# A change to a kernel

A Trainium2 kernel in Tile. Each change is traced through the code before it is run; then its result is given, and at the end why.

## The inputs

From the reference program:

~~~python
D_MODEL = 1024
BATCH = 1
SEQ = 512
DEPTH = 2
DA_HEADS = 4
DA_QK_DIM = 64
DA_V_DIM = 2 * DA_QK_DIM
RET_HEADS = 4
RET_QK_DIM = 64
RET_V_DIM = 64
RET_CHUNK = 128
SC_WIDTH = 256
SC_GROUPS = 4
CONV_W = 3
D_FF = 2816
REL_BUCKETS = 32
REL_MAX_DIST = 128
ROPE_THETA = 10000.0
Q_BLOCK = 128
EPS = 1e-6
N_BRANCH = 3
DA_QK_W = DA_HEADS * 2 * DA_QK_DIM
DA_V_W = DA_HEADS * DA_V_DIM
RET_QK_W = RET_HEADS * RET_QK_DIM
RET_V_W = RET_HEADS * RET_V_DIM
IN_SPLITS = (DA_QK_W, DA_QK_W, DA_V_W,
             RET_QK_W, RET_QK_W, RET_V_W, RET_V_W,
             SC_WIDTH, SC_WIDTH, SC_WIDTH,
             N_BRANCH * D_MODEL)
IN_WIDTH = 2 * DA_QK_W + DA_V_W + 2 * RET_QK_W + 2 * RET_V_W + 3 * SC_WIDTH + N_BRANCH * D_MODEL
kernel_name = "hybrid_gated_diffattn_retention_shortconv"
_drawn_inputs = setup_inputs
def setup_inputs(seed: int = 0) -> dict:
    key = jax.random.key(seed)
    ks = jax.random.split(key, 24)
    f32 = jnp.float32
    nrm = lambda k, shape, s: jax.random.normal(k, shape, f32) * s
    gain = lambda k, shape: 1.0 + 0.05 * jax.random.normal(k, shape, f32)
    return {
        "x": nrm(ks[0], (BATCH, SEQ, D_MODEL), 1.0),
        "rel_bias": nrm(ks[1], (REL_BUCKETS, DA_HEADS), 0.5),
        "norm_mix_g": gain(ks[2], (DEPTH, D_MODEL)),
        "w_in": nrm(ks[3], (DEPTH, D_MODEL, IN_WIDTH), D_MODEL ** -0.5),
        "b_gate": nrm(ks[4], (DEPTH, N_BRANCH * D_MODEL), 0.02),
        "da_q_norm_g": gain(ks[5], (DEPTH, DA_QK_DIM)),
        "da_k_norm_g": gain(ks[6], (DEPTH, DA_QK_DIM)),
        "da_lambda": nrm(ks[7], (DEPTH, 4, DA_QK_DIM), 0.1),
        "da_subln_g": gain(ks[8], (DEPTH, DA_V_DIM)),
        "ret_norm_g": gain(ks[9], (DEPTH, RET_V_DIM)),
        "sc_conv_w": nrm(ks[10], (DEPTH, CONV_W, SC_WIDTH), CONV_W ** -0.5),
        "sc_conv_b": nrm(ks[11], (DEPTH, SC_WIDTH), 0.02),
        "w_branch_da": nrm(ks[12], (DEPTH, DA_V_W, D_MODEL), DA_V_W ** -0.5),
        "w_branch_ret": nrm(ks[13], (DEPTH, RET_V_W, D_MODEL), RET_V_W ** -0.5),
        "w_branch_sc": nrm(ks[14], (DEPTH, SC_WIDTH, D_MODEL), SC_WIDTH ** -0.5),
        "w_out": nrm(ks[15], (DEPTH, D_MODEL, D_MODEL), 0.5 * D_MODEL ** -0.5),
        "norm_ffn_g": gain(ks[16], (DEPTH, D_MODEL)),
        "w_ffn_in": nrm(ks[17], (DEPTH, D_MODEL, 2 * D_FF), D_MODEL ** -0.5),
        "ffn_conv_w": nrm(ks[18], (DEPTH, CONV_W, D_FF), CONV_W ** -0.5),
        "ffn_conv_b": nrm(ks[19], (DEPTH, D_FF), 0.02),
        "w_ffn_out": nrm(ks[20], (DEPTH, D_FF, D_MODEL), 0.5 * D_FF ** -0.5),
    }
def setup_inputs(seed=0):
    import zlib
    import numpy as np
    out = dict(_drawn_inputs(seed))
    spreads = {}
    factors = {'b_gate': 8.0,
     'da_q_norm_g': 3.538,
     'da_k_norm_g': 3.935,
     'da_subln_g': 3.94,
     'ret_norm_g': 4.405,
     'sc_conv_b': 7.136,
     'ffn_conv_b': 7.273}
    for name, (base, spread) in spreads.items():
        noise = np.random.default_rng([zlib.crc32(name.encode()), seed]).standard_normal(out[name].shape)
        drawn = base * np.exp(spread * noise) if base else spread * noise
        out[name] = __import__('jax').numpy.asarray(drawn.astype(out[name].dtype))
    for name, factor in factors.items():
        out[name] = (out[name] * factor).astype(out[name].dtype)
    return out
~~~

## The kernel

This version passes the check below.

~~~python
import math
from contextlib import ExitStack
import numpy as np
import concourse.bass as bass
import concourse.tile as tile
from concourse import mybir
from concourse.masks import make_identity
from concourse._compat import with_exitstack
F32 = mybir.dt.float32
F32R = mybir.dt.float32r
I32 = mybir.dt.int32
AF = mybir.ActivationFunctionType
ALU = mybir.AluOpType
AX = mybir.AxisListType
PSUM = bass.MemoryType.PSUM
DRAM = bass.MemoryType.DRAM
P = 128
D = 1024
S = 512
DEPTH = 2
KT = D // P
ST = S // P
H = 4
DFF = 2816
FT = DFF // P
GROUPS = (8, 7, 7)
BUCKETS = 32
MAX_DIST = 128
EPS = 1e-6
BIG = 1.0e30
NTU = 30
STATS = 2
SOME = 5
COVER = 3.9
DONE = object()
HL = 3
G_MIX, G_FFN, B_GATE, G_Q, G_K, G_SUB, G_RET = 0, 8, 16, 40, 41, 42, 43
SC_W, SC_B, FF_W, FF_B, NPAR = 44, 50, 52, 118, 140
@with_exitstack
def trunk(ctx, tc, xT, wr, wh, wt, wda, wret, wsc, wo, wf, w2, par, lamp, relb, onehot, mask, rope, gtab, out):
    nc = tc.nc
    V, A, G, T = nc.vector, nc.scalar, nc.gpsimd, nc.tensor
    cp = ctx.enter_context(tc.tile_pool(name="cp", bufs=1))
    wp = ctx.enter_context(tc.tile_pool(name="wp", bufs=3))
    tp = ctx.enter_context(tc.tile_pool(name="tp", bufs=1))
    sp = ctx.enter_context(tc.tile_pool(name="sp", bufs=4))
    pm = ctx.enter_context(tc.tile_pool(name="pm", bufs=4, space=PSUM))
    pa = ctx.enter_context(tc.tile_pool(name="pa", bufs=4, space=PSUM))
    dr = ctx.enter_context(tc.tile_pool(name="dr", bufs=1, space=DRAM))
    def temp(name, w=S):
        return tp.tile([P, w], F32, tag="s", name=name, bufs=7, padded_shape=[P, S])
    def gslot(name):
        return tp.tile([P, S], F32, tag="g", name=name, bufs=10)
    def pairN(name):
        return tp.tile([P, 2, S], F32R, tag="N", name=name, bufs=10)
    def pairA(name, w=S):
        return tp.tile([P, 2, w], F32R, tag="aT", name=name, bufs=2, padded_shape=[P, 2, S])
    def wide(name, dt=F32R):
        return tp.tile([P, ST, 256], dt, tag="N", name=name, bufs=10)
    def run(steps):
        for _ in steps:
            pass
    def weave(first, second):
        due = 0.0
        for _ in first:
            due += COVER
            while due > 0.0:
                cost = next(second, None)
                if cost is None:
                    break
                due -= cost
        run(second)
    def staggered(tasks):
        t = 0
        while tasks:
            live = []
            for start, task in tasks:
                if start <= t and next(task, DONE) is DONE:
                    continue
                live.append((start, task))
            tasks = live
            t += 1
            yield
    def small(n, name):
        return sp.tile([P, n], F32, tag=f"s{n}", name=name, bufs=8)
    def main(name):
        return pm.tile([P, S], F32, tag="main", name=name)
    def aux(name):
        return pa.tile([P, S], F32, tag="aux", name=name)
    def weights(src, name):
        n = src.shape[1]
        with tc.high_priority():
            raw = wp.tile([P, n], F32, tag="raw", bufs=2, name="raw_" + name, padded_shape=[P, D])
            nc.sync.dma_start(raw, src)
            tag, bufs = ("", HL) if 2 * n > D else ("b", 2)
            hi, lo = [
                wp.tile([P, n], F32R, tag=t + tag, name=f"{t}_{name}", padded_shape=[P, D if n > D // 2 else D // 2], bufs=bufs)
                for t in ("hi", "lo")
            ]
            A.copy(hi, raw)
            V.tensor_tensor(lo, raw, hi.bitcast(F32), ALU.subtract)
        return hi, lo
    def mm3(o, a, b, start, stop):
        T.matmul(o, a[0], b[0], start=start, stop=False)
        T.matmul(o, a[0], b[1], start=False, stop=False)
        T.matmul(o, a[1], b[0], start=False, stop=stop)
    def split(src, hi, lo, g=None):
        if g is None:
            A.copy(hi, src)
            V.tensor_tensor(lo, src, hi.bitcast(F32), ALU.subtract)
        else:
            A.activation(hi, src, AF.Copy, scale=g)
            V.scalar_tensor_tensor(lo, src, g, hi.bitcast(F32), ALU.mult, ALU.subtract)
        return hi, lo
    def split2(src, t, g=None):
        n = src.shape[-1]
        return split(src, t[:, 0, :n], t[:, 1, :n], g)
    ident = cp.tile([P, P], F32, name="ident")
    make_identity(nc, ident)
    ones = cp.tile([P, P], F32, name="ones")
    G.memset(ones, 1.0)
    warm = cp.tile([P, 1], F32, name="warm")
    A.activation(warm, ones[:, 0:1], AF.Tanh)
    pars = []
    for l in range(DEPTH):
        p_ = cp.tile([P, NPAR], F32, name=f"par{l}")
        with tc.high_priority():
            nc.sync.dma_start(p_, par[l])
        pars.append(p_)
    x = [cp.tile([P, S], F32, name=f"x{k}") for k in range(KT)]
    def load_x(k):
        with tc.high_priority():
            nc.sync.dma_start(x[k], xT[:, k])
    rope_t = cp.tile([P, 2, ST, 64], F32, name="rope_t")
    gtab_t = cp.tile([P, ST, 8], F32, name="gtab_t")
    mask_t = cp.tile([P, P], F32, name="mask_t")
    bias_t = cp.tile([P, H, S], F32, name="bias_t")
    def constants():
        nc.sync.dma_start(gtab_t, gtab)
        nc.sync.dma_start(rope_t, rope)
        nc.sync.dma_start(mask_t, mask)
    def biases():
        rb = cp.tile([BUCKETS + 1, H], F32, name="rb")
        V.memset(rb[BUCKETS : BUCKETS + 1], -BIG)
        G.dma_start(rb[:BUCKETS], relb)
        line = dr.tile([H, 640], F32, name="line")
        for a, b in ((0, 512), (512, 640)):
            oh = temp(f"oh{a}", b - a)[: BUCKETS + 1]
            G.dma_start(oh, onehot[:, a:b])
            ps = aux(f"psb{a}")
            T.matmul(ps[:H, : b - a], rb, oh, start=True, stop=True)
            row = temp(f"line{a}", b - a)[:H]
            V.tensor_copy(row, ps[:H, : b - a])
            G.dma_start(line[:, a:b], row)
        skew = dr.tile([H, P * 640], F32, name="skew")
        G.dma_start(skew.rearrange("h (p n) -> h p n", n=640), line.unsqueeze(1).broadcast_to([H, P, 640]))
        src = skew[:, 127 : 127 + 639 * P].rearrange("h (p n) -> p h n", n=639)
        G.dma_start(bias_t, src[:, :, :S])
    pads = [cp.tile([P, S + 2], F32, name=f"pad{i}") for i in range(2)]
    for t in pads:
        G.memset(t[:, 0:2], 0.0)
    state = cp.tile([P, 2, ST - 1, P], F32R, name="state")
    G.memset(state.bitcast(F32), 0.0)
    qz = [cp.tile([P, ST, 2, P], F32R, name=f"qz{a}") for a in range(2)]
    for t in qz:
        G.memset(t.bitcast(F32), 0.0)
    def rsqrt(f, v, n, name):
        t = sp.tile([P, n], F32, tag=f"nt{n}", name=f"nt{name}", bufs=2)
        V.tensor_scalar(t.bitcast(I32), v.bitcast(I32), 1, None, ALU.logical_shift_right)
        V.tensor_scalar(f.bitcast(I32), t.bitcast(I32), -1.0, float(0x5F3759DF), ALU.mult, ALU.add)
        for _ in range(3):
            V.scalar_tensor_tensor(t, f, -0.5, f, ALU.mult, ALU.mult)
            V.tensor_tensor(t, t, v, ALU.mult)
            V.scalar_tensor_tensor(f, t, 1.5, f, ALU.add, ALU.mult)
    def split_x(l, which, name, k):
        hi = cp.tile([P, S], F32R, tag=f"xh{k}", name=f"xh{k}_{name}")
        lo = cp.tile([P, S], F32R, tag=f"xl{k}", name=f"xl{k}_{name}")
        return split(x[k], hi, lo, pars[l][:, which + k : which + k + 1])
    def norm_x(name):
        ss = temp(f"ss{name}")
        A.activation(ss, x[0], AF.Square)
        for k in range(1, KT):
            sq = temp(f"sq{k}{name}")
            A.activation(sq, x[k], AF.Square)
            V.tensor_tensor(ss, ss, sq, ALU.add)
        ps = aux(f"pss{name}")
        for st in range(ST):
            T.matmul(ps[:, st : st + 1], ss[:, st * P : (st + 1) * P], ones[:, 0:1], start=True, stop=True)
        ms = small(4, f"ms{name}")
        V.tensor_scalar(ms, ps[:, 0:4], 1.0 / D, EPS, ALU.mult, ALU.add)
        r = sp.tile([P, 4], F32, tag="r", name=f"r{name}", bufs=2)
        rsqrt(r, ms, 4, name)
        diag = temp(f"diag{name}")
        for st in range(ST):
            V.tensor_scalar(diag[:, st * P : (st + 1) * P], ident, r[:, st : st + 1], None, ALU.mult)
        pr = aux(f"pr{name}")
        T.matmul(pr, ones, diag, start=True, stop=True)
        rB = sp.tile([P, S], F32, tag="rB", name=f"rB{name}", bufs=1)
        A.copy(rB, pr)
        return r, rB
    def project(xg, ps, w):
        for k, xk in enumerate(xg):
            sl = slice(k * P, (k + 1) * P)
            mm3(ps, (w[0][:, sl], w[1][:, sl]), xk, k == 0, k == len(xg) - 1)
    def rms_cols(sq, n, scale, name):
        ms = small(n, f"ms{name}")
        V.tensor_reduce(ms, sq, AX.X, ALU.add)
        s = scale if isinstance(scale, float) else scale
        V.tensor_scalar(ms, ms, s, EPS, ALU.mult, ALU.add)
        f = small(n, f"f{name}")
        rsqrt(f, ms, n, name)
        return f
    def transposes(src, name):
        ps = aux(name)
        for st in range(ST):
            T.transpose(ps[:, st * P : (st + 1) * P], src(st), ident)
        return ps
    def conv(dst, padt, wcol, bcol):
        A.activation(dst, padt[:, 2 : S + 2], AF.Identity, bias=bcol, scale=wcol(2))
        V.scalar_tensor_tensor(dst, padt[:, 1 : S + 1], wcol(1), dst, ALU.mult, ALU.add)
        V.scalar_tensor_tensor(dst, padt[:, 0:S], wcol(0), dst, ALU.mult, ALU.add)
    def layer(l):
        pt = pars[l]
        L = f"L{l}"
        lam_init = 0.8 - 0.6 * math.exp(-0.3 * l)
        xg = []
        if l:
            xg = [split_x(l, G_MIX, f"m{L}", k) for k in range(KT)]
        def natural(src, w, name, evacuate):
            ps = [main(f"pn{name}{st}")[:, :w] for st in range(ST)]
            for u in range(4):
                new = range(len(xg), min(KT, (2, 4, KT, KT)[u]))
                for k in new:
                    load_x(k)
                hi, lo = weights(src[u], f"n{name}{u}")
                with tc.high_priority():
                    for k in new:
                        xg.append(split_x(l, G_MIX, f"m{L}", k))
                for st in range(ST):
                    cols = slice(st * P, (st + 1) * P)
                    for j in range(2):
                        k = 2 * u + j
                        sl = slice(j * w, (j + 1) * w)
                        mm3(
                            ps[st],
                            (xg[k][0][:, cols], xg[k][1][:, cols]),
                            (hi[:, sl], lo[:, sl]),
                            k == 0,
                            k == KT - 1,
                        )
                    if u == 3:
                        evacuate(st, ps[st])
                yield w / 100.0
        rr = []
        g8 = lambda t: t.rearrange("p (g d) -> p g d", d=64)
        def evacuate_rqk(st, ps):
            pre = temp(f"pre{st}{L}")
            V.tensor_tensor(g8(pre), g8(ps), rret[:, st].unsqueeze(2).broadcast_to([P, 8, 64]), ALU.mult)
            t = gslot(f"rr{st}{L}")
            tb = temp(f"tb{st}{L}")
            cs = rope_t[:, 0, st].unsqueeze(1).broadcast_to([P, 8, 64])
            sn = rope_t[:, 1, st].unsqueeze(1).broadcast_to([P, 8, 64])
            V.tensor_tensor(g8(t), g8(pre), cs, ALU.mult)
            V.tensor_tensor(g8(tb)[:, :, 0:32], g8(pre)[:, :, 32:64], sn[:, :, 0:32], ALU.mult)
            V.tensor_tensor(g8(tb)[:, :, 32:64], g8(pre)[:, :, 0:32], sn[:, :, 32:64], ALU.mult)
            V.tensor_tensor(t, t, tb, ALU.add)
            rr.append(t)
        first = natural(wr[l, 0], S, f"rqk{L}", evacuate_rqk)
        for _ in range(STATS):
            next(first)
        if not l:
            for _ in range(3 - STATS):
                next(first)
            constants()
        r, rB = norm_x(f"m{L}")
        r2 = small(4, f"r2{L}")
        V.tensor_tensor(r2, r, r, ALU.mult)
        V.tensor_scalar(r2, r2, 1.0 / 64, None, ALU.mult)
        rh = small(4, f"rh{L}")
        V.tensor_scalar(rh, r, 0.5, None, ALU.mult)
        rqk = sp.tile([P, ST, 2, 2], F32, tag="rqk", name=f"rqk{L}", bufs=2)
        rb_ = r.unsqueeze(2).broadcast_to([P, ST, 2])
        V.tensor_scalar(rqk[:, :, 0], rb_, -0.125, None, ALU.mult)
        V.tensor_scalar(rqk[:, :, 1], rb_, 1.0, None, ALU.mult)
        rret = sp.tile([P, ST, 8], F32, tag="rret", name=f"rret{L}", bufs=2)
        V.tensor_tensor(rret, gtab_t, r.unsqueeze(2).broadcast_to([P, ST, 8]), ALU.mult)
        run(first)
        if not l:
            biases()
        lpt = temp(f"lam{L}", 256).rearrange("p (a d) -> p a d", d=64)
        G.dma_start(lpt, lamp[l].partition_broadcast(P))
        lp = temp(f"lp{L}", 128).rearrange("p (a d) -> p a d", a=2)
        V.tensor_tensor(lp, lpt[:, 0::2], lpt[:, 1::2], ALU.mult)
        ls = small(2, f"ls{L}")
        V.tensor_reduce(ls, lp, AX.X, ALU.add)
        A.activation(ls, ls, AF.Exp)
        nlam = sp.tile([P, 1], F32, tag="nlam", name=f"nlam{L}", bufs=2)
        V.tensor_tensor(nlam, ls[:, 1:2], ls[:, 0:1], ALU.subtract)
        V.tensor_scalar(nlam, nlam, -lam_init, None, ALU.add)
        rv = [pairN(f"rv{b}{L}").rearrange("p a (s e) -> p a s e", s=2) for b in range(2)]
        sg = wide(f"sg{L}", F32)
        def evacuate_rvg(st, ps):
            A.activation(sg[:, st], ps[:, 256:512], AF.Tanh, scale=rh[:, st : st + 1])
            split(ps[:, 0:256], rv[st // 2][:, 0, st % 2], rv[st // 2][:, 1, st % 2], r[:, st : st + 1])
            V.scalar_tensor_tensor(sg[:, st], sg[:, st], 1.0, ps[:, 256:512], ALU.add, ALU.mult)
        run(natural(wr[l, 1], S, f"rvg{L}", evacuate_rvg))
        qkv = [None] * H
        def head_chunk(h):
            nat = wide(f"nat{h}{L}", F32)
            v = pairN(f"v{h}{L}")
            ms = small(16, f"msqk{h}{L}")
            def evacuate(st, ps):
                sl = slice(st * P, (st + 1) * P)
                A.copy(nat[:, st], ps[:, 0:256])
                A.activation(ps[:, 0:256], ps[:, 0:256], AF.Square)
                split(ps[:, 256:384], v[:, 0, sl], v[:, 1, sl], r[:, st : st + 1])
                V.tensor_reduce(ms[:, 4 * st : 4 * st + 4], g8(ps[:, 0:256]), AX.X, ALU.add)
            qkv[h] = nat, v
            yield from natural(wh[l, h], 384, f"h{h}{L}", evacuate)
            m4 = ms.rearrange("p (s g) -> p s g", g=4)
            V.tensor_tensor(m4, m4, r2.unsqueeze(2).broadcast_to([P, ST, 4]), ALU.mult)
            V.tensor_scalar(ms, ms, EPS, None, ALU.add)
            f = small(16, f"fqk{h}{L}")
            rsqrt(f, ms, 16, f"qk{h}{L}")
            yield 0.5
            V.tensor_tensor(f, f, rqk.rearrange("p s a b -> p (s a b)"), ALU.mult)
            n4 = nat.rearrange("p s (g d) -> p (s g) d", d=64)
            V.tensor_tensor(n4, n4, f.unsqueeze(2).broadcast_to([P, 16, 64]), ALU.mult)
        om = [None] * KT
        def attention(h):
            while not ready[h]:
                next(rest)
            nat, v = qkv[h]
            qk = []
            for n, gc in ((0, G_Q), (1, G_K)):
                ps = transposes(lambda st: nat[:, st, n * P : (n + 1) * P], f"pt{n}{h}{L}")
                qk.append(split2(ps, pairN(f"qk{n}{h}{L}"), pt[:, gc : gc + 1]))
            q, k = qk
            yield
            yield
            o = sp.tile([P, S], F32, tag="o", name=f"o{h}{L}", bufs=2)
            zs = sp.tile([P, 4], F32, tag="zs", name=f"zs{h}{L}", bufs=2)
            ms = sp.tile([P, 4], F32, tag="mso", name=f"mso{h}{L}", bufs=2)
            st_ = [{} for _ in range(ST)]
            def scores(i):
                W = (i + 1) * P
                nm = f"{h}{i}{L}"
                qs = slice(i * P, (i + 1) * P)
                z = small(2, f"z{nm}")
                e = []
                for m in range(2):
                    rows = slice(m * 64, (m + 1) * 64)
                    pS = aux(f"pS{m}{nm}")
                    mm3(pS[:, :W], (q[0][rows, qs], q[1][rows, qs]), (k[0][rows, :W], k[1][rows, :W]), True, True)
                    s_ = temp(f"s{m}{nm}", W)
                    mn = small(1, f"mn{m}{nm}")
                    V.tensor_tensor_reduce(s_, pS[:, :W], bias_t[:, h, S - W : S], 1.0, 3.0e38, ALU.add, ALU.min, mn)
                    A.activation(s_, s_, AF.Exp, bias=mn, scale=-1.0, accum_out=z[:, m : m + 1])
                    e.append(s_)
                st_[i].update(z=z, e=e)
            def combine(i):
                z, e = st_[i]["z"], st_[i]["e"]
                c = small(2, f"c{h}{i}{L}")
                V.reciprocal(c, z)
                V.tensor_copy(zs[:, i : i + 1], c[:, 0:1])
                V.scalar_tensor_tensor(c[:, 1:2], c[:, 1:2], nlam, z[:, 0:1], ALU.mult, ALU.mult)
                V.scalar_tensor_tensor(e[0], e[1], c[:, 1:2], e[0], ALU.mult, ALU.add)
            def turn(i):
                W = (i + 1) * P
                e = st_[i]["e"]
                pT = aux(f"pT{h}{i}{L}")
                for J in range(i + 1):
                    T.transpose(pT[:, J * P : (J + 1) * P], e[0][:, J * P : (J + 1) * P], ident)
                st_[i]["a"] = split2(pT[:, :W], pairA(f"aT{h}{i}{L}"))
            def values(i):
                if i % 2 == 0:
                    st_[0]["po"] = aux(f"po{i}{h}{L}").rearrange("p (i a e) -> p i a e", i=2, a=2)
                oi = st_[0]["po"][:, i % 2]
                ah, al = st_[i]["a"]
                qs = slice(i * P, (i + 1) * P)
                for J in range(i + 1):
                    js = slice(J * P, (J + 1) * P)
                    T.matmul(oi, ah[:, js], v[:, :, js], start=J == 0, stop=False)
                    T.matmul(oi[:, 0], al[:, js], v[:, 0, js], start=False, stop=J == i)
                A.copy(o[:, qs], oi[:, 0])
                V.tensor_tensor(o[:, qs], o[:, qs], oi[:, 1], ALU.add)
                A.activation(oi[:, 0], o[:, qs], AF.Square, scale=zs[:, i : i + 1], accum_out=ms[:, i : i + 1])
            for t in range(ST + 1):
                if t < ST:
                    scores(t)
                if t:
                    turn(t - 1)
                yield
                if t < ST:
                    combine(t)
                if t:
                    values(t - 1)
                yield
            V.tensor_scalar(ms, ms, 1.0 / P, EPS, ALU.mult, ALU.add)
            f = small(4, f"fo{h}{L}")
            rsqrt(f, ms, 4, f"o{h}{L}")
            V.scalar_tensor_tensor(f, f, 1.0 - lam_init, zs, ALU.mult, ALU.mult)
            V.tensor_tensor(
                o.rearrange("p (g d) -> p g d", d=P),
                o.rearrange("p (g d) -> p g d", d=P),
                f.unsqueeze(2).broadcast_to([P, 4, P]),
                ALU.mult,
            )
            yield
            yield
            ps = transposes(lambda st: o[:, st * P : (st + 1) * P], f"pto{h}{L}")
            om[h] = split2(ps, pairN(f"om{h}{L}"), pt[:, G_SUB : G_SUB + 1])
            yield
        kn = (wide(f"knh{L}"), wide(f"knl{L}"))
        def retention(p):
            if p == 0:
                for st in range(ST):
                    split(rr[st][:, 256:512], kn[0][:, st], kn[1][:, st])
            rT = []
            for c in (p, 2 + p):
                ps = transposes(lambda st: rr[st][:, c * P : (c + 1) * P], f"ptr{c}{L}")
                rT.append(split2(ps, pairN(f"rT{c}{L}")))
            rq, rk = rT
            for hh in range(2):
                b = slice(hh * 64, (hh + 1) * 64)
                A.copy(qz[0][b, :, hh], rq[0][b].bitcast(F32).rearrange("p (n i) -> p n i", n=ST))
                V.tensor_copy(qz[1][b, :, hh], rq[1][b].bitcast(F32).rearrange("p (n i) -> p n i", n=ST))
            yield
            yield
            es = slice(p * P, (p + 1) * P)
            pR = aux(f"pR{p}{L}")
            for m in range(ST - 1):
                kv = (kn[0][:, m, es], kn[1][:, m, es]), (rv[m // 2][:, 0, m % 2, es], rv[m // 2][:, 1, m % 2, es])
                mm3(pR[:, m * P : (m + 1) * P], *kv, True, True)
            R = temp(f"R{p}{L}", 3 * P)
            A.copy(R, pR[:, : 3 * P])
            V.tensor_tensor(R[:, P : 2 * P], R[:, P : 2 * P], R[:, 0:P], ALU.add)
            V.tensor_tensor(R[:, 2 * P : 3 * P], R[:, 2 * P : 3 * P], R[:, P : 2 * P], ALU.add)
            R3 = R.rearrange("p (n e) -> p n e", e=P)
            for hh in range(2):
                b = slice(hh * 64, (hh + 1) * 64)
                split(R3[b, :, b], state[b, 0, :, b], state[b, 1, :, b])
            o = temp(f"onr{p}{L}")
            ov = o.rearrange("p (n h d) -> p n h d", n=ST, h=2)
            PT = [None, None]
            def scores(b):
                pS = aux(f"pS{p}{b}{L}")
                for n in (2 * b, 2 * b + 1):
                    ns = slice(n * P, (n + 1) * P)
                    mm3(pS[:, n % 2 * 256 : n % 2 * 256 + 256], (rk[0][:, ns], rk[1][:, ns]), (qz[0][:, n], qz[1][:, n]), True, True)
                d_ = temp(f"rd{p}{b}{L}")
                V.tensor_tensor(
                    d_.rearrange("p (n i) -> p n i", n=ST),
                    pS.rearrange("p (n i) -> p n i", n=ST),
                    mask_t.unsqueeze(1).broadcast_to([P, ST, P]),
                    ALU.mult,
                )
                PT[b] = split2(d_, pairA(f"PT{p}{b}{L}"))
            def values(b):
                po = aux(f"por{p}{b}{L}").rearrange("p (n h a e) -> p n h a e", n=2, h=2, a=2)
                for n in (2 * b, 2 * b + 1):
                    ns = slice(n * P, (n + 1) * P)
                    on = po[:, n % 2]
                    for hh in range(2):
                        hs = slice((2 * p + hh) * 64, (2 * p + hh + 1) * 64)
                        cols = slice((n % 2 * 2 + hh) * P, (n % 2 * 2 + hh + 1) * P)
                        T.matmul(on[:, hh], PT[b][0][:, cols], rv[b][:, :, n % 2, hs], start=hh == 0, stop=False)
                        T.matmul(on[:, hh, 0], PT[b][1][:, cols], rv[b][:, 0, n % 2, hs], start=False, stop=n == 0 and hh == 1)
                    if n:
                        mm3(on[:, :, 0], (rq[0][:, ns], rq[1][:, ns]), (state[:, 0, n - 1], state[:, 1, n - 1]), False, True)
                oh = ov[:, 2 * b : 2 * b + 2]
                A.copy(oh, po[:, :, :, 0])
                V.tensor_tensor(oh, oh, po[:, :, :, 1], ALU.add)
            scores(0)
            yield
            scores(1)
            yield
            values(0)
            yield
            values(1)
            o8 = o.rearrange("p (g d) -> p g d", d=64)
            sq = temp(f"sqr{p}{L}")
            sqv = sq.rearrange("p (g d) -> p g d", d=64)
            A.activation(sqv, o8, AF.Square)
            f = rms_cols(sqv, 8, 1.0 / 64, f"r{p}{L}")
            yield
            fv = f.rearrange("p (n a) -> p n a", a=2)
            V.tensor_tensor(fv, fv, rh.unsqueeze(2).broadcast_to([P, ST, 2]), ALU.mult)
            V.tensor_tensor(o8, o8, f.unsqueeze(2).broadcast_to([P, 8, 64]), ALU.mult)
            onv = o.rearrange("p (n e) -> p n e", n=ST)
            V.tensor_tensor(onv, onv, sg[:, :, es], ALU.mult)
            yield
            yield
            ps = transposes(lambda st: o[:, st * P : (st + 1) * P], f"ptor{p}{L}")
            om[4 + p] = split2(ps, pairN(f"omr{p}{L}"), pt[:, G_RET : G_RET + 1])
            yield
        def proj_T(u, name):
            w = weights(wt[l, u], f"t{L}{u}")
            ps = main(f"pt{name}")
            project(xg, ps, w)
            return ps
        def shortconv(j):
            ev = []
            for b in (1, 2, 0):
                if ev:
                    yield 5.2
                e = gslot(f"sc{b}{j}{L}")
                V.tensor_tensor(e, proj_T(2 * b + j, f"sc{b}{j}{L}"), rB, ALU.mult)
                ev.append(e)
            padt = pads[j]
            V.tensor_tensor(padt[:, 2 : S + 2], ev[0], ev[1], ALU.mult)
            y = gslot(f"scy{j}{L}")
            wc = SC_W + 3 * j
            conv(y, padt, lambda t: pt[:, wc + t : wc + t + 1], pt[:, SC_B + j : SC_B + j + 1])
            V.tensor_tensor(y, y, ev[2], ALU.mult)
            om[6 + j] = split2(y, pairN(f"oms{j}{L}"))
            yield 5.2
        bh = sp.tile([P, 24], F32, tag="bh", name=f"bh{L}", bufs=1)
        V.tensor_scalar(bh, pt[:, B_GATE : B_GATE + 24], 0.5, None, ALU.mult)
        def gate(b, d):
            j = b * KT + d
            t = gslot(f"gt{j}{L}")
            V.tensor_tensor(t, proj_T(6 + j, f"g{j}{L}"), rB, ALU.mult)
            A.activation(t, t, AF.Tanh, bias=bh[:, j : j + 1], scale=0.5)
            return t
        def branch(t, d, b, w, ks, mats):
            ps = main(f"pb{d}{b}{L}")
            for n, k in enumerate(ks):
                sl = slice(k * P, (k + 1) * P)
                mm3(ps, (w[0][:, sl], w[1][:, sl]), mats[n], n == 0, n == len(ks) - 1)
            V.scalar_tensor_tensor(t, t, 1.0, ps, ALU.add, ALU.mult)
        acc = [None] * KT
        def side(b, src, mats):
            for d in range(KT):
                t = gate(b, d)
                yield 5.2
                if d % 2 == 0:
                    w = weights(src[l, d // 2], f"b{b}{L}{d}")
                branch(t, d, b, w, range(2 * (d % 2), 2 * (d % 2) + 2), mats())
                if acc[d] is None:
                    acc[d] = t
                else:
                    V.tensor_tensor(acc[d], acc[d], t, ALU.add)
                yield 1.3
        ready = [False] * H
        def filler():
            side2 = side(2, wsc, lambda: om[6:8])
            def some(n):
                for _ in range(n):
                    yield next(side2)
            between = (shortconv(0), shortconv(1), some(SOME))
            for h in range(H):
                yield from head_chunk(h)
                ready[h] = True
                if h < H - 1:
                    yield from between[h]
            yield from side2
            yield from side(1, wret, lambda: om[4:6])
        rest = filler()
        weave(staggered([(4 * p, retention(p)) for p in range(2)] + [(6 + 8 * h, attention(h)) for h in range(H)]), rest)
        y = []
        for d in range(KT):
            t = gate(0, d)
            branch(t, d, 0, weights(wda[l, d], f"bd{L}{d}"), range(4), om[0:4])
            V.tensor_tensor(t, acc[d], t, ALU.add)
            y.append(split2(t, pairN(f"y{d}{L}")))
        for e in range(KT):
            w = weights(wo[l, e], f"o{L}{e}")
            ps = main(f"po{e}{L}")
            project(y, ps, w)
            V.scalar_tensor_tensor(x[e], ps, 0.5, x[e], ALU.mult, ALU.add)
        xg = [split_x(l, G_FFN, f"f{L}", k) for k in range(KT)]
        rB = None
        f0 = 0
        for grp, width in enumerate(GROUPS):
            act = []
            for fi in range(width):
                f = f0 + fi
                ps = main(f"pg{f}{L}")
                project(xg, ps, weights(wf[l, 2 * f], f"fg{L}{f}"))
                if rB is None:
                    _, rB = norm_x(f"f{L}")
                padt = pads[f % 2]
                V.tensor_tensor(padt[:, 2 : S + 2], ps, rB, ALU.mult)
                c = temp(f"c{f}{L}")
                wc = FF_W + 3 * f
                conv(c, padt, lambda t: pt[:, wc + t : wc + t + 1], pt[:, FF_B + f : FF_B + f + 1])
                th = temp(f"fth{f}{L}")
                A.activation(th, c, AF.Tanh, scale=0.5)
                V.scalar_tensor_tensor(c, th, 1.0, c, ALU.add, ALU.mult)
                ps = main(f"pu{f}{L}")
                project(xg, ps, weights(wf[l, 2 * f + 1], f"fu{L}{f}"))
                u = temp(f"u{f}{L}")
                V.tensor_tensor(u, ps, rB, ALU.mult)
                V.tensor_tensor(u, u, c, ALU.mult)
                at = pairN(f"act{f}{L}")
                act.append(split2(u, at))
            for d in range(KT):
                w = weights(w2[l, d, :, f0 * P : (f0 + width) * P], f"w2{L}{grp}{d}")
                ps = main(f"p2{grp}{d}{L}")
                project(act, ps, w)
                V.scalar_tensor_tensor(x[d], ps, 0.5, x[d], ALU.mult, ALU.add)
                if l == DEPTH - 1 and grp == len(GROUPS) - 1:
                    nc.sync.dma_start(out[:, d], x[d])
            f0 += width
    for l in range(DEPTH):
        layer(l)
def _consts():
    f = np.float32
    onehot = np.zeros((BUCKETS + 1, 640), f)
    half = BUCKETS // 2
    for n in range(640):
        dist = 511 - n
        if dist < 0:
            onehot[BUCKETS, n] = -1.0
            continue
        b = dist
        if dist >= half:
            b = half + int(math.log(dist / half) / math.log(MAX_DIST / half) * (BUCKETS - half))
            b = min(b, BUCKETS - 1)
        onehot[b, n] = -1.0
    inv = (f(10000.0) ** (-np.arange(32, dtype=f) / f(32))).astype(f)
    ang = (np.arange(S, dtype=f)[:, None] * inv[None, :]).astype(f).astype(np.float64)
    cs, sn = np.cos(ang), np.sin(ang)
    table = np.stack([np.concatenate([cs, cs], 1), np.concatenate([-sn, sn], 1)], 0).astype(f)
    rope = np.ascontiguousarray(table.reshape(2, ST, P, 64).transpose(2, 0, 1, 3))
    mask = (np.arange(P)[None, :] >= np.arange(P)[:, None]).astype(f)
    pos = np.arange(S, dtype=np.float64)
    gtab = np.zeros((P, ST, 4, 2), f)
    for c in range(4):
        for b in range(2):
            g = np.float64(np.log1p(-(2.0 ** (-5.0 - (2 * (c % 2) + b)))))
            col = np.exp(g * pos) if c < 2 else np.exp(-g * pos) / 8.0
            gtab[:, :, c, b] = col.reshape(ST, P).T
    return onehot, mask, rope, gtab.reshape(P, ST, 8)
def _layout(i):
    C = np.ascontiguousarray
    def cols(w, n):
        L, kk, _ = w.shape
        return C(w.reshape(L, kk // P, P, n, P).transpose(0, 3, 2, 1, 4)).reshape(L, n, P, kk)
    w_in = i["w_in"]
    nat = np.concatenate([w_in[:, :, o + h * P : o + (h + 1) * P] for h in range(H) for o in (0, 512, 1024)], 2)
    def rows(w, n, width):
        return C(w.reshape(DEPTH, 4, 2, P, n, width).transpose(0, 4, 1, 3, 2, 5)).reshape(DEPTH, n, 4, P, 2 * width)
    def two(w):
        return C(cols(w, KT).reshape(DEPTH, 4, 2, P, 256).transpose(0, 1, 3, 2, 4)).reshape(DEPTH, 4, P, 512)
    a = {}
    a["xT"] = C(i["x"][0].T.reshape(KT, P, S).transpose(1, 0, 2))
    a["wr"] = rows(w_in[:, :, 1536:2560], 2, S)
    a["wh"] = rows(nat, H, 384)
    a["wt"] = cols(w_in[:, :, 2560:], NTU)
    a["wda"] = cols(i["w_branch_da"], KT)
    a["wret"] = two(i["w_branch_ret"])
    a["wsc"] = two(i["w_branch_sc"])
    a["wo"] = cols(i["w_out"], KT)
    wf = i["w_ffn_in"].reshape(DEPTH, KT, P, 2, FT, P).transpose(0, 4, 3, 2, 1, 5)
    a["wf"] = C(wf).reshape(DEPTH, 2 * FT, P, KT * P)
    a["w2"] = cols(i["w_ffn_out"], KT)
    par = np.zeros((DEPTH, P, NPAR), np.float32)
    par[:, :, G_MIX : G_MIX + 8] = i["norm_mix_g"].reshape(DEPTH, KT, P).transpose(0, 2, 1)
    par[:, :, G_FFN : G_FFN + 8] = i["norm_ffn_g"].reshape(DEPTH, KT, P).transpose(0, 2, 1)
    par[:, :, B_GATE : B_GATE + 24] = i["b_gate"].reshape(DEPTH, 24, P).transpose(0, 2, 1)
    par[:, :, G_Q] = np.concatenate([i["da_q_norm_g"]] * 2, 1)
    par[:, :, G_K] = np.concatenate([i["da_k_norm_g"]] * 2, 1)
    par[:, :, G_SUB] = i["da_subln_g"]
    par[:, :, G_RET] = np.concatenate([i["ret_norm_g"]] * 2, 1)
    par[:, :, SC_W : SC_W + 6] = i["sc_conv_w"].reshape(DEPTH, 3, 2, P).transpose(0, 3, 2, 1).reshape(DEPTH, P, 6)
    par[:, :, SC_B : SC_B + 2] = i["sc_conv_b"].reshape(DEPTH, 2, P).transpose(0, 2, 1)
    par[:, :, FF_W : FF_W + 66] = i["ffn_conv_w"].reshape(DEPTH, 3, FT, P).transpose(0, 3, 2, 1).reshape(DEPTH, P, 66)
    par[:, :, FF_B : FF_B + 22] = i["ffn_conv_b"].reshape(DEPTH, FT, P).transpose(0, 2, 1)
    a["par"] = par
    a["lamp"] = C(i["da_lambda"])
    a["relb"] = C(i["rel_bias"])
    a["onehot"], a["mask"], a["rope"], a["gtab"] = _consts()
    return a
_ORDER = ["xT", "wr", "wh", "wt", "wda", "wret", "wsc", "wo", "wf", "w2", "par", "lamp", "relb", "onehot", "mask", "rope", "gtab"]
def kernel(**inputs):
    import concourse.bacc as _bacc
    from concourse.bass_utils import run_bass_kernel_spmd as _run
    arrays = _layout({k: np.asarray(v) for k, v in inputs.items()})
    nc = _bacc.Bacc("TRN2", target_bir_lowering=False, num_devices=1)
    maps, args = {}, []
    for name in _ORDER:
        a = arrays[name]
        maps[f"in_{name}"] = a
        args.append(nc.dram_tensor(f"in_{name}", a.shape, mybir.dt.from_np(a.dtype), kind="ExternalInput").ap())
    args.append(nc.dram_tensor("out_0", (P, KT, S), F32, kind="ExternalOutput").ap())
    with tile.TileContext(nc, schedule_with_timeline_sim=True) as tc:
        trunk(tc, *args)
    r = _run(nc, [maps], core_ids=[0])
    got = r.results[0]["out_0"]
    return np.ascontiguousarray(got.transpose(1, 0, 2).reshape(D, S).T)[None]
~~~

## The check

Each version is built for the chip and then run in the instruction-level simulator with its race detector on. The run must end, and the outputs must be finite and agree with the reference within bounds. A version can fail by a data race, a semaphore race, a deadlock, NaN or inf, wrong values, a read of memory that it has not written, or a refusal by the build. The simulator fills memory that was never written with NaN and refuses most reads of bytes that still belong to an earlier tile. Tile gives a tile its slot at its first write; tiles of one tag take their slots in the order in which the code first writes them, while other ready work may be reordered; a deadlock over slots is found when the kernel is built.

## Change 1, to the kernel above

~~~diff
--- before.py
+++ after.py
@@ -30,6 +30,8 @@
 BIG = 1.0e30
 NTU = 30
 STATS = 2
+WARM = 8
+SINGLE = 2
 SOME = 5
 COVER = 3.9
 DONE = object()
@@ -87,19 +89,30 @@
         return pm.tile([P, S], F32, tag="main", name=name)
     def aux(name):
         return pa.tile([P, S], F32, tag="aux", name=name)
-    def weights(src, name):
+    starting = [True]
+    def ordered(i):
+        if starting[0]:
+            tc.keep_in_program_order(i)
+        return i
+    def load_w(src, name):
         n = src.shape[1]
         with tc.high_priority():
             raw = wp.tile([P, n], F32, tag="raw", bufs=2, name="raw_" + name, padded_shape=[P, D])
-            nc.sync.dma_start(raw, src)
+            ordered(nc.sync.dma_start(raw, src))
+        return raw
+    def split_w(raw, name):
+        n = raw.shape[1]
+        with tc.high_priority():
             tag, bufs = ("", HL) if 2 * n > D else ("b", 2)
             hi, lo = [
                 wp.tile([P, n], F32R, tag=t + tag, name=f"{t}_{name}", padded_shape=[P, D if n > D // 2 else D // 2], bufs=bufs)
                 for t in ("hi", "lo")
             ]
-            A.copy(hi, raw)
-            V.tensor_tensor(lo, raw, hi.bitcast(F32), ALU.subtract)
+            ordered(A.copy(hi, raw))
+            ordered(V.tensor_tensor(lo, raw, hi.bitcast(F32), ALU.subtract))
         return hi, lo
+    def weights(src, name):
+        return split_w(load_w(src, name), name)
     def mm3(o, a, b, start, stop):
         T.matmul(o, a[0], b[0], start=start, stop=False)
         T.matmul(o, a[0], b[1], start=False, stop=False)
@@ -109,8 +122,8 @@
             A.copy(hi, src)
             V.tensor_tensor(lo, src, hi.bitcast(F32), ALU.subtract)
         else:
-            A.activation(hi, src, AF.Copy, scale=g)
-            V.scalar_tensor_tensor(lo, src, g, hi.bitcast(F32), ALU.mult, ALU.subtract)
+            ordered(A.activation(hi, src, AF.Copy, scale=g))
+            ordered(V.scalar_tensor_tensor(lo, src, g, hi.bitcast(F32), ALU.mult, ALU.subtract))
         return hi, lo
     def split2(src, t, g=None):
         n = src.shape[-1]
@@ -121,21 +134,23 @@
     G.memset(ones, 1.0)
     warm = cp.tile([P, 1], F32, name="warm")
     A.activation(warm, ones[:, 0:1], AF.Tanh)
-    pars = []
-    for l in range(DEPTH):
-        p_ = cp.tile([P, NPAR], F32, name=f"par{l}")
-        with tc.high_priority():
-            nc.sync.dma_start(p_, par[l])
-        pars.append(p_)
+    ps = pa.tile([P, S], F32, tag="aux", name="ps_warm")
+    for _ in range(WARM):
+        T.matmul(ps[:, :P], ones, ones, start=True, stop=True)
+    pars = [cp.tile([P, NPAR], F32, name=f"par{l}") for l in range(DEPTH)]
+    with tc.high_priority():
+        ordered(nc.sync.dma_start(pars[0], par[0]))
     x = [cp.tile([P, S], F32, name=f"x{k}") for k in range(KT)]
     def load_x(k):
         with tc.high_priority():
-            nc.sync.dma_start(x[k], xT[:, k])
+            ordered(nc.sync.dma_start(x[k], xT[:, k]))
     rope_t = cp.tile([P, 2, ST, 64], F32, name="rope_t")
     gtab_t = cp.tile([P, ST, 8], F32, name="gtab_t")
     mask_t = cp.tile([P, P], F32, name="mask_t")
     bias_t = cp.tile([P, H, S], F32, name="bias_t")
     def constants():
+        for l in range(1, DEPTH):
+            nc.sync.dma_start(pars[l], par[l])
         nc.sync.dma_start(gtab_t, gtab)
         nc.sync.dma_start(rope_t, rope)
         nc.sync.dma_start(mask_t, mask)
@@ -229,27 +244,31 @@
         def natural(src, w, name, evacuate):
             ps = [main(f"pn{name}{st}")[:, :w] for st in range(ST)]
             for u in range(4):
-                new = range(len(xg), min(KT, (2, 4, KT, KT)[u]))
-                for k in new:
-                    load_x(k)
-                hi, lo = weights(src[u], f"n{name}{u}")
-                with tc.high_priority():
+                for ks in (((2 * u,), (2 * u + 1,)) if u < SINGLE and len(xg) < KT else ((2 * u, 2 * u + 1),)):
+                    new = range(len(xg), max(len(xg), ks[-1] + 1))
                     for k in new:
-                        xg.append(split_x(l, G_MIX, f"m{L}", k))
-                for st in range(ST):
-                    cols = slice(st * P, (st + 1) * P)
-                    for j in range(2):
-                        k = 2 * u + j
-                        sl = slice(j * w, (j + 1) * w)
-                        mm3(
-                            ps[st],
-                            (xg[k][0][:, cols], xg[k][1][:, cols]),
-                            (hi[:, sl], lo[:, sl]),
-                            k == 0,
-                            k == KT - 1,
-                        )
-                    if u == 3:
-                        evacuate(st, ps[st])
+                        load_x(k)
+                    cols = slice((ks[0] % 2) * w, (ks[-1] % 2 + 1) * w)
+                    raw = load_w(src[u, :, cols], f"n{name}{ks[0]}")
+                    with tc.high_priority():
+                        for k in new:
+                            xg.append(split_x(l, G_MIX, f"m{L}", k))
+                    hi, lo = split_w(raw, f"n{name}{ks[0]}")
+                    if len(xg) == KT:
+                        starting[0] = False
+                    for st in range(ST):
+                        cols = slice(st * P, (st + 1) * P)
+                        for j, k in enumerate(ks):
+                            sl = slice(j * w, (j + 1) * w)
+                            mm3(
+                                ps[st],
+                                (xg[k][0][:, cols], xg[k][1][:, cols]),
+                                (hi[:, sl], lo[:, sl]),
+                                k == 0,
+                                k == KT - 1,
+                            )
+                        if ks[-1] == KT - 1:
+                            evacuate(st, ps[st])
                 yield w / 100.0
         rr = []
         g8 = lambda t: t.rearrange("p (g d) -> p g d", d=64)
@@ -348,10 +367,12 @@
                 qs = slice(i * P, (i + 1) * P)
                 z = small(2, f"z{nm}")
                 e = []
-                for m in range(2):
-                    rows = slice(m * 64, (m + 1) * 64)
-                    pS = aux(f"pS{m}{nm}")
-                    mm3(pS[:, :W], (q[0][rows, qs], q[1][rows, qs]), (k[0][rows, :W], k[1][rows, :W]), True, True)
+                pS2 = [aux(f"pS{m}{nm}") for m in range(2)]
+                for n, (a, b) in enumerate(((0, 0), (0, 1), (1, 0))):
+                    for m in range(2):
+                        rows = slice(m * 64, (m + 1) * 64)
+                        T.matmul(pS2[m][:, :W], q[a][rows, qs], k[b][rows, :W], start=n == 0, stop=n == 2)
+                for m, pS in enumerate(pS2):
                     s_ = temp(f"s{m}{nm}", W)
                     mn = small(1, f"mn{m}{nm}")
                     V.tensor_tensor_reduce(s_, pS[:, :W], bias_t[:, h, S - W : S], 1.0, 3.0e38, ALU.add, ALU.min, mn)
~~~

### Trace

1. The hunks, in order.
 - Constants `WARM = 8` and `SINGLE = 2` are added.
 - `weights` is divided into `load_w` (tag `raw`, 2 slots) and `split_w` (tags `hi`/`lo` or `hib`/`lob`). `ordered` wraps their DMA, ScalarE and VectorE instructions.
 - The scaled arm of `split` is wrapped in `ordered`.
 - A warm-up tile `ps_warm` (tag `aux`, one bank) takes eight matmuls. The `pars[0]` load stays at the start.
 - `load_x` is wrapped, and the `pars[1]` load moves into `constants()`.
 - `natural` gets an inner loop over `ks`. It changes which `x[k]` are loaded per trip, the weight column slices, and the place of the two splits.
 - In attention, `scores` interleaves the matmuls of its two maps over two `aux` tiles.

2. `load_w` and `split_w`. For a single k tile, `src[u, :, cols]` is [128, 512], so `raw` is [128, 512] padded to 1024 columns. In `split_w`, `2 * n > D` is 1024 > 1024, false, so tag `b` with 2 slots and 512 padded columns is used. For a pair, n = 1024 selects the tag with `HL` = 3 slots. Every other caller goes through `weights`, which chains the two calls on the same bytes. Sizes agree.

3. Can the ordering marks close a slot cycle? The marked sequence begins: par0 DMA, x0 DMA, raw0 DMA, x0 split, weight 0 split, x1 DMA, raw1 DMA, x1 split, weight 1 split. raw for k=2 needs the slot of raw0, whose readers are the weight 0 split, earlier in the list. `hib` for k=2 needs the k=0 matmuls finished; these depend only on x0's split and weight 0's split, also earlier. No marked instruction needs a later one. What `tc.keep_in_program_order` does beyond its name is not in the printed lines, so the verdict does not rest on it.

4. Warm-up. `ones` is written by `G.memset(ones, 1.0)` before the eight matmuls, which are [128,128] by [128,128] into 128 fp32 columns, 512 bytes of one bank. Each has `start=True`, so nothing accumulates, and nothing reads the result. Its accessors are those matmuls alone, so the slot can be freed for the next `aux` tile. The outer `ps` is not the `ps` of any nested function, as each assigns its own.

5. `pars[1]`. It is first read in `layer(1)`; `constants()` runs in `layer(0)` under `if not l`, and its loop over `range(1, DEPTH)` writes it. Written before read.

6. `natural` in layer 0, weights and columns. For u=0: ks=(0,) gives columns 0:512, ks=(1,) gives (1%2)*512 = 512 to 1024. The matmul uses `sl` with j=0, so 0:512 of the half tile. For u=2, ks=(4,5) gives 0:1024 and j=0,1 pick the halves. start is at k=0 and stop at k=7. `evacuate` runs when `ks[-1] == 7`, once per `st`. The products are unchanged.

7. `natural`, loading of x. The former rule was `min(KT, (2, 4, KT, KT)[u])`: after u=0 two tiles, after u=1 four, after u=2 all eight. The new rule is `range(len(xg), max(len(xg), ks[-1] + 1))`. By hand in layer 0:
 - u=0: k=0, then k=1; `len(xg)` is 2.
 - u=1: k=2, then k=3; `len(xg)` is 4.
 - u=2: ks=(4,5), range(4, 6); `len(xg)` is 6.
 - u=3: ks=(6,7), range(6, 8); `len(xg)` is 8.
 So x[6] and x[7] are now loaded one trip later. Does anything between u=2 and u=3 read them?

8. The caller. `for _ in range(STATS): next(first)` with `STATS = 2` advances through u=0 and u=1. Under `if not l`, `range(3 - STATS)` gives one more `next`, u=2, then `constants()`. The next line is `r, rB = norm_x(f"m{L}")`, and only later comes `run(first)`, which performs u=3. When `norm_x` is traced, `load_x` has been called for k=0..5 only.

9. What `norm_x` reads. It does `A.activation(ss, x[0], AF.Square)` and then `for k in range(1, KT)` does `A.activation(sq, x[k], AF.Square)`, k up to 7. For k=6 and k=7 the tiles from `x = [cp.tile(...)]` have no writer so far: their only first write is `load_x`. No other line in layer 0 writes x before `wo`, much later. Could the scheduler still place the loads first? Dependencies come from the traced order, so a read traced before a write has no writer to wait for, and the later DMA becomes a write after that read. Raising the DMA's priority does not turn that relation round. The two `Square` activations therefore read unwritten bytes.

10. A second dependency points the same way. u=3's `evacuate_rqk` needs `rret`, computed from `r`, which comes from `norm_x`; the code therefore puts `norm_x` before u=3 by necessity, and the reads of x[6] and x[7] stay ahead of their loads. The finding holds on every schedule.

11. Layer 1. `xg` is full from the comprehension, `len(xg) < KT` is false, each u uses the pair, and `new` is empty. All x tiles are then written; this layer is not affected.

12. `scores`. For m=0 rows 0:64 and for m=1 rows 64:128 run interleaved, on two row tiles. The Trainium skill's PSUM page warns that different row tiles may not write one bank at once; here `pS2` holds two `aux` tiles, [128, 512] fp32 = 2048 bytes, one bank each, both live. Each bank gets start on n=0 and stop on n=2 with the same three products as `mm3`. `aux` has 4 slots; with a `po` tile held across two turns, two score tiles and one `pT` make four, and score tiles free once `V.tensor_tensor_reduce` has read them. That access is in order.

13. Weighing. The step 12 interleaving and the step 3 slots close. The fault that is met is in the first layer's statistics: x[6] and x[7] are squared before any load has been issued for them. It is certain, and comes before any result. NaN would follow from the filled memory, but the first event is the read itself. The forecast is a failure by a read of memory that was never written.

Verdict before the run: it reads memory that it has not written, or goes out of bounds (chance of passing: 3 in 100).

### Result

The version read memory that it had not written, or went out of bounds.

~~~text
RuntimeError: Attempt to read data for sbuf tensor x6_102 (id: 17) accessed memory that's uninitialized
~~~

## Trying a fix

Steps 7 to 9 found this fault: the message's `x6_102` is `x[6]`, squared in `norm_x` while its `load_x` waits for u=3; `x[7]` would follow. All eight loads must be traced by u=2, so the line that sets `new` is mended.

~~~diff
--- before.py
+++ after.py
@@ -246,5 +246,5 @@
             for u in range(4):
                 for ks in (((2 * u,), (2 * u + 1,)) if u < SINGLE and len(xg) < KT else ((2 * u, 2 * u + 1),)):
-                    new = range(len(xg), max(len(xg), ks[-1] + 1))
+                    new = range(len(xg), max(len(xg), ks[-1] + 1 if u < SINGLE else KT))
                     for k in new:
                         load_x(k)
~~~

At u=2 `new` becomes range(4, 8), so x[4] to x[7] are loaded and split before `norm_x`; at u=3 and in layer 1 it is empty. The single-tile trips stay. Two more loads and splits join the marked sequence, but need only par0, their x tiles and slots of their own, so no slot cycle appears. The remaining risk is a second fault in `scores` or the warm-up, behind the first; it weighs little. Chance of passing: 90 in 100.

The patched version passed the check.

The run confirms that loading all eight tiles by u=2 removes the unwritten read; the patched version was not run on a chip. It cures the fault and keeps the single-tile trips. It gives up the later loading of x[6] and x[7], and the marks on the weights of u=3. "Two more loads and splits join the marked sequence" is wrong: change 1 already marks them at u=3, where `starting[0]` is still true. The patch moves them to u=2, where `starting[0]` now turns false, so the weight load and split of u=3 leave the sequence. "must be traced by u=2" is too strict: the loads could stand beside `constants()`, before `norm_x`, with u=3 left to split them. The hunks for `scores` and the warm-up passed along with the rest and were not tested alone.

## Why change 1 failed

The rule joins the check's terms to Tile's taking of dependencies from the traced order: a read needs a write that is traced before it, and a load traced later can only wait for that read. Before the change `(2, 4, KT, KT)[u]` protected the statistics. By the code a chip would be harmed too (not run): stale bytes would enter the sum of squares, and so `r` and `rB`.

The trace in hindsight. The forecast was right. Steps 7 to 9 decided it, and step 10 rightly shows that u=3 cannot go first, since its evacuation needs `rret`.

Step 12's "make four" covers one head only: `attention` yields 15 times and heads start 8 apart, so two can overlap. The slot doubts of steps 3 and 12 were settled for the failing version by its build having finished, since the simulator was reached, and for the patched version by its pass. The failing run stopped before the interleaved scores; the patched version ran them and passed, which agrees with step 12's verdict on them. Step 3 left `tc.keep_in_program_order` open, and nothing rested on it.

To carry over. When a change makes loads lazier inside a generator that its caller advances part-way, count which tiles are loaded at the point where it pauses, and compare that with what the caller reads before it resumes.
